# A change to a kernel

A Trainium2 kernel in raw Bass. Each change is traced through the code before it is run; then its result is given, and at the end why.

## The inputs

From the reference program:

~~~python
D_MODEL = 2048
BATCH = 1
SEQ = 256
DEPTH = 1
CHUNK = 64
D_PLE = 256
FOX_HEAD_DIM = 64
FOX_WIDTH = D_MODEL // 2
FOX_HEADS = FOX_WIDTH // FOX_HEAD_DIM
Q_BLOCK = 128
SSD_HEAD_DIM = 64
SSD_WIDTH = D_MODEL // 2
SSD_HEADS = SSD_WIDTH // SSD_HEAD_DIM
SSD_GROUPS = 2
SSD_STATE = 128
SSD_CONV = 4
SSD_CONV_DIM = SSD_WIDTH + 2 * SSD_GROUPS * SSD_STATE
MIX_WIDTH = FOX_WIDTH + SSD_WIDTH
IN_SPLITS = [
    FOX_WIDTH,
    FOX_WIDTH,
    FOX_WIDTH,
    FOX_HEADS,
    SSD_WIDTH,
    SSD_GROUPS * SSD_STATE,
    SSD_GROUPS * SSD_STATE,
    SSD_WIDTH,
    SSD_HEADS,
]
IN_COLS = int(sum(IN_SPLITS))
D_FF = 5632
FFN_CONV = 3
EPS = 1e-6
kernel_name = "hybrid_fox_ssd_convffn_ple"
_drawn_inputs = setup_inputs
def setup_inputs(seed: int = 0) -> dict:
    key = jax.random.key(seed)
    ks = jax.random.split(key, 24)
    f32 = jnp.float32
    def nrm(k, shape, scale):
        return jax.random.normal(k, shape, f32) * scale
    def gain(k, shape):
        return 1.0 + 0.05 * jax.random.normal(k, shape, f32)
    dt0 = jnp.exp(jax.random.uniform(ks[8], (DEPTH, SSD_HEADS), f32,
                                     np.log(1e-3).astype(np.float32), np.log(1e-1).astype(np.float32)))
    dt_bias = dt0 + jnp.log(-jnp.expm1(-dt0))
    return {
        "x": jax.random.normal(ks[0], (BATCH, SEQ, D_MODEL), f32),
        "p": jax.random.normal(ks[1], (DEPTH, BATCH, SEQ, D_PLE), f32),
        "mix_norm_w": gain(ks[2], (DEPTH, D_MODEL)),
        "w_in": nrm(ks[3], (DEPTH, D_MODEL, IN_COLS), D_MODEL ** -0.5),
        "fox_forget_bias": jax.random.uniform(ks[4], (DEPTH, FOX_HEADS), f32, 1.0, 4.0),
        "ssd_conv_w": nrm(ks[5], (DEPTH, SSD_CONV, SSD_CONV_DIM), SSD_CONV ** -0.5),
        "ssd_conv_b": nrm(ks[6], (DEPTH, SSD_CONV_DIM), 0.02),
        "ssd_dt_bias": dt_bias,
        "ssd_A_log": jnp.log(jax.random.uniform(ks[7], (DEPTH, SSD_HEADS), f32, 1.0, 16.0)),
        "ssd_D": gain(ks[9], (DEPTH, SSD_HEADS)),
        "ssd_norm_w": gain(ks[10], (DEPTH, SSD_WIDTH)),
        "w_out": nrm(ks[11], (DEPTH, MIX_WIDTH, D_MODEL), MIX_WIDTH ** -0.5),
        "ffn_norm_w": gain(ks[12], (DEPTH, D_MODEL)),
        "w_gate_up": nrm(ks[13], (DEPTH, D_MODEL, 2 * D_FF), D_MODEL ** -0.5),
        "ffn_conv_w": nrm(ks[14], (DEPTH, FFN_CONV, D_FF), FFN_CONV ** -0.5),
        "ffn_conv_b": nrm(ks[15], (DEPTH, D_FF), 0.02),
        "w_down": nrm(ks[16], (DEPTH, D_FF, D_MODEL), D_FF ** -0.5),
        "ple_norm_w": gain(ks[17], (DEPTH, D_MODEL)),
        "w_ple_gate": nrm(ks[18], (DEPTH, D_MODEL, D_MODEL), D_MODEL ** -0.5),
        "w_ple_proj": nrm(ks[19], (DEPTH, D_PLE, D_MODEL), D_PLE ** -0.5),
        "final_norm_w": gain(ks[20], (D_MODEL,)),
    }
def setup_inputs(seed=0):
    import zlib
    import numpy as np
    out = dict(_drawn_inputs(seed))
    spreads = {}
    factors = {'ssd_conv_b': 3.428, 'ffn_conv_b': 6.964, 'ple_norm_w': 8.0}
    for name, (base, spread) in spreads.items():
        noise = np.random.default_rng([zlib.crc32(name.encode()), seed]).standard_normal(out[name].shape)
        drawn = base * np.exp(spread * noise) if base else spread * noise
        out[name] = __import__('jax').numpy.asarray(drawn.astype(out[name].dtype))
    for name, factor in factors.items():
        out[name] = (out[name] * factor).astype(out[name].dtype)
    return out
~~~

## The kernel

This version passes the check below. Parts that the changes do not touch are left out, as marked.

~~~python
from contextlib import ExitStack
import concourse.bass as bass
from concourse import mybir
F32 = mybir.dt.float32
F32R = mybir.dt.float32r
BF16 = mybir.dt.bfloat16
ALU = mybir.AluOpType
ACT = mybir.ActivationFunctionType
AX_X = mybir.AxisListType.X
P = 128
EPS = 1e-6
MASKED = -1e30
RING = 4
CHUNK = 1024
COLS = 512
MT = COLS // P
# ... lines 17 to 20 left out
def build(nc, x, p, mix_norm_w, w_in, fox_forget_bias, ssd_conv_w, ssd_conv_b, ssd_dt_bias, ssd_A_log,
          ssd_D, ssd_norm_w, w_out, ffn_norm_w, w_gate_up, ffn_conv_w, ffn_conv_b, w_down, ple_norm_w,
          w_ple_gate, w_ple_proj, final_norm_w, out):
    _, T, D = x.shape
    TT = T // P
    KD = D // P
# ... lines 27 to 49 left out
    win_v, wout_v, wgu_v, wdn_v, wpg_v, wpp_v = map(rows, (w_in, w_out, w_gate_up, w_down, w_ple_gate, w_ple_proj))
    class Group:
        def __init__(self, name, view, col, operand, banks, chunks, by_token=False, cols=COLS):
# ... lines 53 to 55 left out
    SET_A, SET_B, SET_C, SET_D = (2, 3), (4, 5), (0, 1), (6, 7)
# ... lines 57 to 60 left out
    for n, c in in_cols:
        banks = lambda: (SET_A, SET_B)[len(in_groups) % 2]
# ... lines 63 to 72 left out
    front = [(g, c) for g in in_groups for c in range(g.chunks)]
# ... lines 74 to 77 left out
    NDN = D // COLS
# ... lines 79 to 93 left out
    with ctx:
        def sb(name, shape, dt=F32):
            return ctx.enter_context(nc.sbuf_tensor(name, shape, dt))
        def sem(name):
            return ctx.enter_context(nc.semaphore(name))
# ... lines 99 to 101 left out
        w_raw = sb("w_raw", [P, RING, CHUNK])
        w_hi, w_lo = sb("w_hi", [P, RING, CHUNK], F32R), sb("w_lo", [P, RING, CHUNK], F32R)
# ... lines 104 to 106 left out
        par_mix = sb("par_mix", [P, KD])
# ... lines 108 to 166 left out
        mix_rows = at("mix_rows", [KD, P], offset=60 * K1)
# ... lines 168 to 170 left out
        bias_tok, a_tok = (at(n, [P, 2 * H], offset=70 * K1 + (12 + i) * 8 * H) for i, n in enumerate(("bias_tok", "a_tok")))
        idle_in = at("idle_in", [P, COLS], BF16, offset=72 * K1)
        mixHi, mixLo = at("mixHi", [P, KD, T], F32R, 0), at("mixLo", [P, KD, T], F32R, 16 * K1)
# ... lines 174 to 180 left out
        gate_x = at("gate_x", [P, TT, COLS], offset=16 * K1)
        pg_sig = at("pg_sig", [P, TT, COLS], offset=20 * K1)
        gain_fin = at("gain_fin", [P, D], offset=24 * K1)
        squares = at("squares", [P, COLS], offset=32 * K1)
        out_ssq = at("out_ssq", [P, TT, NDN], offset=34 * K1)
        last_hi, last_lo = (at(n, [P, KP - 1, CHUNK], F32R, offset=36 * K1 + 4 * CHUNK * (KP - 1) * i)
                            for i, n in enumerate(("last_hi", "last_lo")))
        out_sum, out_root, out_rms = (at(n, [P, TT], offset=34 * K1 + 128 * (i + 1))
                                      for i, n in enumerate(("out_sum", "out_root", "out_rms")))
        unread = at("unread", [P, 1], offset=34 * K1 + 512)
        ps = ctx.enter_context(nc.psum_tensor("ps", [P, 8, 512], F32))
        par_ffn, par_ple = (par[:, 0, i * KD:(i + 1) * KD] for i in range(2))
        o = 2 * KD
        par_ssdn, o = par[:, 0, o:o + WT], o + WT
        par_cb, o = par[:, 0, o:o + CT], o + CT
        par_fb = par[:, 0, o:o + FT]
        par_spans = (o + FT, KC * CT + FT, 2 * FT)
        assert max(par_spans) <= P
        par_cw = [par[:, 1, i * CT:(i + 1) * CT] for i in range(KC)]
# ... lines 200 to 206 stand in the diff
        x_landed = [sem(f"x_landed{j}") for j in range(len(X_PIECES))]
        fd_landed, small_landed, alog_landed = sem("fd_landed"), sem("small_landed"), sem("alog_landed")
        pool_step, consts_made, masks_made = sem("pool_step"), sem("consts_made"), sem("masks_made")
        par_turned, par_copied, p_turned, p_hi_made, p_lo_made = map(
            sem, ("par_turned", "par_copied", "p_turned", "p_hi_made", "p_lo_made"))
        x_turned, x_new = sem("x_turned"), sem("x_new")
        h_hi_made, h_lo_made = sem("h_hi_made"), sem("h_lo_made")
        x_squared, x_summed, root_made, rms_col_made, rms_spread, rms_made = map(
            sem, ("x_squared", "x_summed", "root_made", "rms_col_made", "rms_spread", "rms_made"))
        rms_placed = sem("rms_placed")
        dve_evac = sem("dve_evac")
        part_made, part_added, qk_scaled, qk_landed, conv_first = map(
            sem, ("part_made", "part_added", "qk_scaled", "qk_landed", "conv_first"))
        conv_step, silu_made = sem("conv_step"), sem("silu_made")
        xs_turned, xdt_made, xdt_hi_made, xdt_lo_made = map(sem, ("xs_turned", "xdt_made", "xdt_hi_made", "xdt_lo_made"))
        cb_ready, cb_copied = sem("cb_ready"), sem("cb_copied")
        wfd_hi_made, wfd_lo_made, fd_ready, fd_step, fd_abs, fd_exp, a_exp = map(
            sem, ("wfd_hi_made", "wfd_lo_made", "fd_ready", "fd_step", "fd_abs", "fd_exp", "a_exp"))
        fd_copied, fd_turned, falls_made, falls_turned, cum_made, cum_turned = map(
            sem, ("fd_copied", "fd_turned", "falls_made", "falls_turned", "cum_made", "cum_turned"))
        fox_rows_made, dt_copied = sem("fox_rows_made"), sem("dt_copied")
        d_paired = sem("d_paired")
        ssd_rows_made, ssd_rows_out, falls_bounded = sem("ssd_rows_made"), sem("ssd_rows_out"), sem("falls_bounded")
        q_filled, fox_rows_out, fox_rows_landed = sem("q_filled"), sem("fox_rows_out"), sem("fox_rows_landed")
        spread_landed = [sem(f"spread_landed{s}") for s in range(ROWS_AHEAD)]
        v_hi_made, v_lo_made = sem("v_hi_made"), sem("v_lo_made")
        s_ready, max_made, prob_made, inv_made, prob_normed, prob_turned, prob_hi_made, prob_lo_made = map(
            sem, ("s_ready", "max_made", "prob_made", "inv_made", "prob_normed", "prob_turned", "prob_hi_made", "prob_lo_made"))
        o_ready, y_part_made, y_made = map(sem, ("o_ready", "y_part_made", "y_made"))
        decay_made, m_made, m_hi_made, m_lo_made, yo_ready, yo_part_made, y_summed, ys_made = map(
            sem, ("decay_made", "m_made", "m_hi_made", "m_lo_made", "yo_ready", "yo_part_made", "y_summed", "ys_made"))
        z_scaled, z_made, gated, y_squared, y_sums_made, y_root_made, y_rms_made, y_normed = map(
            sem, ("z_scaled", "z_made", "gated", "y_squared", "y_sums_made", "y_root_made", "y_rms_made", "y_normed"))
        mix_hi_made, mix_lo_made = sem("mix_hi_made"), sem("mix_lo_made")
        ffn_part, ffn_step, ffn_silu, ffn_act, ffn_hi, ffn_lo = map(
            sem, ("ffn_part", "ffn_step", "ffn_silu", "ffn_act", "ffn_hi", "ffn_lo"))
        ffn_out, ffn_gain, gain_fin_landed, stored = map(sem, ("ffn_out", "ffn_gain", "gain_fin_landed", "stored"))
        gate_first, ple_sig, ple_mul, out_added, out_squared, out_gained = map(
            sem, ("gate_first", "ple_sig", "ple_mul", "out_added", "out_squared", "out_gained"))
        out_sum_made, out_root_made, out_rms_made = map(sem, ("out_sum_made", "out_root_made", "out_rms_made"))
        out_final, out_final_act = sem("out_final"), sem("out_final_act")
        block = ctx.enter_context(nc.Block())
        def load_chunk(sp, n, src, q=0):
# ... lines 250 to 255 stand in the diff
            for a in range(2):
                sp.dma_start(w_raw[:, n % RING, a * COLS:(a + 1) * COLS].rearrange("p (b c) -> p b c", b=2),
                             src[:, a, :, :]).then_inc(w_landed[n % RING], 16)
        def landed(n, q):
            in_ffn = n_ffn <= n < n_down
            halves = min(max(n - n_ffn + RING, 0), n_down - n_ffn) // RING
            return w_landed[n % RING], 16 * (n // RING + 1 + halves + q * (2 if in_ffn else 1))
        def parts(n):
            if n_last <= n < n_last + KP - 1:
                return last_hi[:, n - n_last, :], last_lo[:, n - n_last, :]
            return w_hi[:, n % RING, :], w_lo[:, n % RING, :]
        def make_hi(act, n, q=0):
            act.wait_ge(*landed(n, q))
            if RING <= n < n_last:
                act.wait_ge(w_used, n + RING * q - RING + 1)
            elif n >= n_last + KP - 1:
                act.wait_ge(w_used, n_last)
            act.activation(parts(n)[0], w_raw[:, n % RING, :], ACT.Copy).then_inc(w_hi_made, 1)
        def make_lo(dve, n, q=0):
            dve.wait_ge(w_hi_made, n + RING * q + 1)
            hi, lo = parts(n)
            dve.tensor_tensor(lo, w_raw[:, n % RING, :], hi, ALU.subtract).then_inc(w_lo_made, 1)
        def chunk_of(g, c):
            k = CHUNK // g.cols
            return g.view[:, k * c:k * c + k, g.col:g.col + g.cols]
        def multiply_by_pass(pe, n, tiles, bank_of, hi_made, lo_made, turn=None):
            def one_pass(parts_, part):
                for i, k, m, start, stop in tiles:
                    dst = ps[:, bank_of[m // 2], (m % 2) * T:(m % 2) * T + T]
                    mm = pe.matmul(dst, parts_[:, n % RING, i * P:(i + 1) * P], h_parts[:, k, part, :],
                                   start=start and m % 2 == 0 and parts_ is w_hi and part == 0,
                                   stop=stop and parts_ is w_lo, skip_group_check=True)
                return mm
            top_k = max(k for _, k, _, _, _ in tiles)
            pe.wait_ge(*hi_made)
            pe.wait_ge(h_hi_made, top_k + 1)
            one_pass(w_hi, 0)
            pe.wait_ge(h_lo_made, top_k + 1)
            one_pass(w_hi, 1)
            if turn is not None:
                turn()
            pe.wait_ge(*lo_made)
            return one_pass(w_lo, 0)
        def multiply_wide(pe, n, both_of, bank_of, first, last, q=0):
            pe.wait_ge(w_lo_made, n + RING * q + 1)
            tiles = CHUNK // P
            for i in range(tiles):
# ... lines 303 to 307 left out
                mm = pe.matmul(ps[:, bank_of[m], :], hi, both.rearrange("p b t -> p (b t)"),
                               start=False, stop=last and k == tiles // len(bank_of) - 1, skip_group_check=True)
            return mm.then_inc(w_used, 1)
        def pair_tiles(first, last):
            return [(kk, m, first and kk == 0, last and kk == 1) for kk in range(2) for m in range(MT)]
        WIDE_BANKS = ((0, 1, 2, 3), (4, 5, 6, 7))
        def turned_x(norm, k):
            if norm == 0:
                bank, turn = X_BANKS[(k // 2) % len(X_BANKS)], k // 2
            else:
                bank = (OUT_SETS, DOWN_SETS)[norm - 1][k // MT][k % MT // 2]
                turn = KD // 2 + NDN * (norm - 1) + k // MT
            return ps[:, bank, k % 2 * T:(k % 2 + 1) * T], turn + 1
        def multiply_group(pe, n, g, c, only=(0, 1)):
# ... lines 322 to 325 left out
            pe.wait_ge(w_lo_made, n + 1)
            order = [(kk, t) for t in range(TT) for kk in range(2)] if last else [(kk, t) for kk in range(2) for t in range(TT)]
            for i, (kk, t) in enumerate(order):
# ... lines 329 to 335 left out
                mm = pe.matmul(dst, b, hi, start=False, stop=last and kk == 1)
                if g.name[:2] == "pg" and last and i == 1:
                    mm.then_inc(gate_first, 1)
            if n < n_last or (last and only == (1,)):
                mm.then_inc(w_used, 1)
        evacuated = {"q0": (dve_evac, 1)} | {n: (part_added, i + 1) for i, n in enumerate(wide_names)}
        evacuated |= {f"v{i}": (v_lo_made, TT * (i + 1)) for i in range(2)}
        NORM = KD // 2
# ... lines 344 to 355 left out
        def wait_banks(pe, name, banks):
# ... lines 357 to 451 left out
        TURN_BANK, SPARE_BANK = 6, 7
        X_BANKS = (0, 1, 6, 7)
        XS_BANKS = (0, 1, 6, 7)
        groups = {g.name: g for g in in_groups + out_groups}
        s_bank = lambda h: S_BANKS[h % 3]
        @block.sync
        def _(sp):
            as_rows = lambda a: a.rearrange("(r p) -> r p", p=P)
            x_v = x[0].rearrange("(t p) n -> p t n", p=P)
# ... lines 461 to 469 stand in the diff
            load_chunk(sp, RING + 1, chunk_of(*front[RING + 1]))
            sp.dma_start(ptok[:, :, :], p[0, 0].rearrange("(t p) c -> p t c", p=P)).then_inc(p_landed, 16)
            sp.dma_start(bias_tok[:, 0:H], fox_forget_bias[0:1, :].to_broadcast([P, H])).then_inc(small_landed, 16)
            sp.dma_start(bias_tok[:, H:2 * H], ssd_dt_bias[0:1, :].to_broadcast([P, H])).then_inc(small_landed, 16)
            sp.dma_start(a_tok[:, H:2 * H], ssd_A_log[0:1, :].to_broadcast([P, H])).then_inc(alog_landed, 16)
            sp.dma_start(d_all[:, :], ssd_D[0:1, :].to_broadcast([P, H])).then_inc(small_landed, 16)
            load_chunk(sp, RING + 2, chunk_of(*front[RING + 2]))
            def param_rows(dst_tile, at_row, src, n):
                sp.dma_start(par_rows[at_row:at_row + n, dst_tile, :], as_rows(src)).then_inc(par_landed, 16)
            row = 0
            for src, n in ((ffn_norm_w[0], KD), (ple_norm_w[0], KD),
# ... lines 481 to 483 left out
            load_chunk(sp, RING + 3, chunk_of(*front[RING + 3]))
            for i in range(KC):
                param_rows(1, i * CT, ssd_conv_w[0, i], CT)
            load_chunk(sp, RING + 4, chunk_of(*front[RING + 4]))
# ... lines 488 to 490 left out
            for n in range(RING + 5, len(front)):
                load_chunk(sp, n, chunk_of(*front[n]))
            gu = wgu_v.rearrange("p k (a n) -> p k a n", a=2)
            for j in range(2):
                for k in range(KU):
                    load_unit_chunk(sp, n_ffn + j * KU + k, gu[:, 2 * k:2 * k + 2, :, j * 2 * P:(j + 1) * 2 * P])
            with sp.Fori(0, NU // 2 - 1) as i:
                for j in range(2):
                    for k in range(KU):
                        load_unit_chunk(sp, n_ffn + (2 + j) * KU + k,
                                        gu[:, 2 * k:2 * k + 2, :, bass.ds(i * (4 * P) + (2 + j) * 2 * P, 2 * P)],
                                        i * (2 * KU // RING))
            for g in range(NDN):
                n0 = n_down + g * KDN
                cols = slice(g * COLS, (g + 1) * COLS)
                for c in range(2):
                    load_chunk(sp, n0 + c, wdn_v[:, 2 * c:2 * c + 2, cols])
                with sp.Fori(0, KDN // RING) as q:
                    for j in range(RING):
                        load_chunk(sp, n0 + 2 + j, wdn_v[:, bass.ds(q * (2 * RING) + 2 * (2 + j), 2), cols], q)
            for i, (g, c) in enumerate(tail):
                load_chunk(sp, n_ple + i, chunk_of(g, c))
                if i == RING:
                    sp.dma_start(gain_fin[:, :], final_norm_w.rearrange("(a n) -> a n", a=1).to_broadcast([P, D])).then_inc(gain_fin_landed, 16)
            out_v = out[0].rearrange("(t p) n -> p t n", p=P)
            for t in range(TT):
                for i in range(NDN // 2):
                    for finished, j in ((out_final, NDN // 2 + i), (out_final_act, i)):
                        sp.wait_ge(finished, t * (NDN // 2) + i + 1)
                        cols = slice(j * COLS, (j + 1) * COLS)
                        sp.dma_start(out_v[:, t, cols], xtok[:, t, cols]).then_inc(stored, 16)
            sp.wait_ge(stored, 16 * TT * NDN)
        @block.gpsimd
        def _(pool):
# ... lines 525 to 555 left out
            with nc.allow_non_contiguous_dma(reason="the forget and dt columns of w_in are 16 wide"):
                pool.wait_ge(w_lo_made, 3)
                pool.dma_start(w_fd[:, :, 0:H], win_v[:, :, c_f:c_f + H]).then_inc(fd_landed, 16)
                pool.dma_start(w_fd[:, :, H:2 * H], win_v[:, :, c_dt:c_dt + H]).then_inc(fd_landed, 16)
# ... lines 560 to 577 left out
            def ferry(name):
                i, tile = qk_names.index(name), MT * int(name[1]) + 2 * "ab".index(name[-1])
# ... lines 580 to 585 left out
                for e, dst in enumerate((qE, qO) if name[0] == "q" else (kE, kO)):
                    r, at_ = slice(e * HD, (e + 1) * HD), q_place[e](tile) if name[0] == "q" else tile
# ... lines 588 to 603 left out
                if b > 0:
                    linked()
                    link(pool.tensor_tensor(sumsq[:, :, :], sumsq[:, :, :], sq[:, :, :], ALU.add))
            linked()
            pool.tensor_tensor(sumsq[:, 0, :], sumsq[:, 0, :], sumsq[:, 1, :], ALU.add).then_inc(y_squared, 1)
        @block.tensor
        def _(pe):
            def keep_busy(times):
# ... lines 612 to 618 stand in the diff
            def turn_x(b):
                for j, (first, _) in enumerate(X_PIECES):
                    if b == first:
                        pe.wait_ge(x_landed[j], 16)
                if b >= len(X_BANKS):
                    pe.wait_ge(h_lo_made, 2 * (b - len(X_BANKS)) + 2)
                for kk in range(2):
                    for t in range(TT):
                        k = 2 * b + kk
# ... lines 628 to 645 stand in the diff
                    turn_x(early + 1)
            def turn_par():
                pe.wait_ge(par_landed, 16 * 12)
                pe.wait_ge(h_lo_made, KD)
                for i, r in enumerate(par_spans):
                    mm = pe.transpose(ps[:, 1, i * P:i * P + r], par_rows[0:r, i, :], ident[0:r, 0:r])
                mm.then_inc(par_turned, 1)
            def turn_p():
                pe.wait_ge(p_landed, 16)
                pe.wait_ge(h_lo_made, KD)
                for kk in range(2):
                    for t in range(TT):
                        mm = pe.transpose(ps[:, 0, kk * T + t * P:kk * T + t * P + P],
                                          ptok[:, t, kk * P:(kk + 1) * P], ident[:, :])
                mm.then_inc(p_turned, 1)
            def spread_rms(norm, bank):
                pe.wait_ge(rms_col_made, norm + 1)
                for t in range(TT):
                    mm = pe.matmul(ps[:, bank, t * P:(t + 1) * P], rms_col[:, t:t + 1].to_broadcast([P, P]), ident[:, :],
                                   start=True, stop=True, skip_group_check=True)
                mm.then_inc(rms_spread, 1)
            def spread_placed(norm, bank):
# ... lines 668 to 673 left out
            def turn_columns(i, banks, new):
                pe.wait_ge(x_new, new)
                for m in range(MT):
                    for t in range(TT):
                        k = MT * i + m
                        mm = pe.transpose(ps[:, banks[m // 2], m % 2 * T + t * P:m % 2 * T + (t + 1) * P],
                                          xtok[:, t, k * P:(k + 1) * P], ident[:, :])
                mm.then_inc(x_turned, 1)
# ... lines 682 to 685 left out
            def fd():
                pe.wait_ge(wfd_lo_made, 1)
                for k in range(KD):
                    pe.matmul(ps[0:4 * H, TURN_BANK, 0:T], w_fd_parts[:, k, :], hHi[:, k, :],
                              start=k == 0, stop=False, skip_group_check=True)
                    mm = pe.matmul(ps[0:2 * H, TURN_BANK, 0:T], w_fd_parts[:, k, 0:2 * H], hLo[:, k, :],
                                   start=False, stop=k == KD - 1, skip_group_check=True)
                mm.then_inc(fd_ready, 1)
            def turn_fd():
                pe.wait_ge(fd_copied, 1)
                for t in range(TT):
                    mm = pe.matmul(ps[:, SPARE_BANK, t * 2 * H:(t + 1) * 2 * H], fd_raw[:, t * P:(t + 1) * P], sel_f[0:4 * H, :],
                                   start=True, stop=True, skip_group_check=True)
                mm.then_inc(fd_turned, 1)
            def turn_falls():
                pe.wait_ge(falls_made, 1)
                for t in range(TT):
                    mm = pe.transpose(ps[0:2 * H, SPARE_BANK, T + t * P:T + (t + 1) * P], fdt[:, 5, t, :], ident[:, :])
                mm.then_inc(falls_turned, 1)
            def cums():
                pe.wait_ge(cum_made, 1)
                for t in range(TT):
                    mm = pe.transpose(ps[:, SPARE_BANK, P + t * 2 * H:P + (t + 1) * 2 * H],
                                      cum[:, t * P:(t + 1) * P], ident[0:2 * H, 0:2 * H])
                mm.then_inc(cum_turned, 1)
            def cb(g):
# ... lines 712 to 716 left out
                for s, l0, width, dst in ((0, 0, T, 0), (1, P, P, T)):
                    mm = pe.matmul(ps[:, SPARE_BANK, dst:dst + width], bcT[:, g, s * P:(s + 1) * P],
                                   bcT[:, G + g, l0:l0 + width], start=True, stop=True, skip_group_check=True)
                mm.then_inc(cb_ready, 1)
            STATE_ORDER = ((probT_hi, 2 * HD, 1), (probT_lo, HD, 1), (probT_lo, HD, 0), (probT_hi, 2 * HD, 0))
            VALUE_ORDER = ((probT_hi, 2 * HD, 0), (probT_hi, 2 * HD, 1), (probT_lo, HD, 1), (probT_lo, HD, 0))
            def fox(i):
                if 2 <= i < H + 2:
# ... lines 725 to 728 left out
                    for b in range(3):
                        mm = pe.transpose(ps[:, TURN_BANK, b * P:(b + 1) * P], prob[:, h % 2, b * P:(b + 1) * P], ident[:, :])
                    mm.then_inc(prob_turned, 1)
                if i >= 3:
# ... lines 733 to 738 left out
                    for n, (probs, width, t) in enumerate(VALUE_ORDER):
                        a, b, dst = ((0, T, 0), (T, 3 * P, P))[t]
                        mm = pe.matmul(ps[0:width, s_bank(h + 1), dst:T], v_parts[:, t, h, 0:width], probs[:, h % 2, a:b],
                                       start=n == 0, stop=n >= 2, skip_group_check=True)
                    mm.then_inc(o_ready, 1)
# ... lines 744 to 761 left out
            def ssd(i):
                if i >= 2:
# ... lines 764 to 769 left out
                    for n, (m, width, t) in enumerate(STATE_ORDER):
                        a, b, dst = ((0, T, 0), (T, 3 * P, P))[t]
                        mm = pe.matmul(ps[0:width, s_bank(h), dst:T], xdt_parts[:, t, h, 0:width], m[:, h % 2, a:b],
                                       start=n == 0, stop=n in (1, 3), skip_group_check=True)
                    mm.then_inc(yo_ready, 1)
            def turn_xs(half):
# ... lines 776 to 782 left out
                for t in range(TT):
                    for j in range(WT // 2):
                        mm = pe.transpose(ps[:, XS_BANKS[TT * half + t], j * P:(j + 1) * P],
                                          xsT[:, WT // 2 * half + j, t * P:(t + 1) * P], ident[:, :])
                    mm.then_inc(xs_turned, 1)
# ... lines 788 to 793 left out
            for n, (g, c) in enumerate(front):
                if c == 0:
                    wait_banks(pe, g.name, g.banks)
# ... lines 797 to 812 left out
            for j in range(2):
                for k in range(KU):
                    if j == 0:
# ... lines 816 to 818 left out
                        pe.wait_ge(h_lo_made, KD + 2 * k + 2)
# ... lines 820 to 834 left out
            for g in range(NDN):
                n0 = n_down + g * KDN
                def chunk(j):
                    n = n0 + j
                    first, last = j == 0, j == KDN - 1
                    pe.wait_ge(w_lo_made, n + 1)
                    order = [(kk, t) for t in range(TT) for kk in range(2)] if last else [(kk, t) for kk in range(2) for t in range(TT)]
                    for kk, t in order:
                        a, b = (o_[:, 2 * j + kk, t * P:(t + 1) * P] for o_ in (actHi, actLo))
                        hi, lo = (w[:, n % RING, kk * COLS:(kk + 1) * COLS] for w in (w_hi, w_lo))
                        dst = ps[:, DOWN_SETS[g][t], :]
                        pe.matmul(dst, a, hi, start=first and kk == 0, stop=False)
                        pe.matmul(dst, a, lo, start=False, stop=False)
                        mm = pe.matmul(dst, b, hi, start=False, stop=last and kk == 1)
                    return mm.then_inc(w_used, 1)
# ... lines 850 to 858 left out
            for n, (g, c) in enumerate(tail):
# ... lines 860 to 870 left out
                if g.name == "pg0":
                    pe.wait_ge(h_lo_made, 2 * KD + 2 * c + 2)
                multiply_group(pe, n_ple + n, g, c, (0, 1) if i < NDN - 1 or g.name[:2] == "pp" else (0,))
                if n == TURN_AFTER - 1:
                    turn_down(NDN - 1)
            for n, (g, c) in enumerate(tail):
                if n >= len(tail) - GROUP and g.name[:2] == "pg":
                    multiply_group(pe, n_ple + n, g, c, (1,))
        @block.scalar
        def _(act):
            def copy(dst, src, scale=1.0):
                return act.activation(dst, src, ACT.Copy, scale=scale)
            def make_h(norm, k, gain):
                source, turn = turned_x(norm, k)
                act.wait_ge(x_turned, turn)
                copy(hHi[:, k, :], source, gain[:, k:k + 1]).then_inc(h_hi_made, 1)
            def square_columns(norm, i):
                for t in range(TT):
                    done_ = TT + NDN * TT * (norm - 1) + TT * i + t
                    act.wait_ge(x_new, NDN * TT * (norm - 1) + TT * i + t + 1)
                    act.wait_ge(x_squared, done_)
                    act.activation(sq[:, :, :], xtok[:, t, i * COLS:(i + 1) * COLS], ACT.Square,
                                   accum_out=x_ssq[:, norm - 1, t, i:i + 1]).then_inc(x_squared, 1)
            def root_x(norm):
                if norm == 0:
                    act.wait_ge(x_squared, TT)
                    act.wait_ge(tables_loaded, 1)
                else:
                    act.wait_ge(x_summed, norm)
                act.activation(root[:, T:T + TT], x_sum[:, norm, :], ACT.Sqrt, bias=eps[:, :], scale=1.0 / D).then_inc(root_made, 1)
# ... lines 901 to 904 left out
            def leave_v(g):
                act.wait_ge(w_used, done[g.name] + 1)
                half = int(g.name[1])
                heads = slice(half * H // 2, (half + 1) * H // 2)
                for t in range(TT):
                    act.activation(v_parts[:, t, heads, 0:HD], ps[:, g.banks[t], :].rearrange("p (h d) -> p h d", d=HD),
                                   ACT.Copy, scale=rms_col[:, t:t + 1]).then_inc(v_hi_made, 1)
            def leave_z(b):
                act.wait_ge(z_scaled, b + 1)
                tiles = zT[:, 2 * b:2 * b + 2, :]
                act.activation(tiles, tiles, ACT.Silu).then_inc(z_made, 1)
            def take_part(g):
                i = wide_names.index(g.name)
                act.wait_ge(w_used, done[g.name] + 1)
                if i >= 2:
                    act.wait_ge(*part_freed[wide_names[i - 2]])
                copy(part_of(g)[:, :, :], ps[:, g.banks[0]:g.banks[0] + 2, T:2 * T]).then_inc(part_made, 1)
# ... lines 922 to 929 left out
            def turn_xs(half):
                heads = slice(half * H // 2, (half + 1) * H // 2)
                for t in range(TT):
                    act.wait_ge(xdt_made, TT * half + t + 1)
                    copy(xdt_parts[:, t, heads, 0:HD],
                         xdt[:, t, half * COLS:(half + 1) * COLS].rearrange("p (h d) -> p h d", d=HD)).then_inc(xdt_hi_made, 1)
            def p_hi():
                act.wait_ge(p_turned, 1)
                copy(pHi[:, :, :], ps[:, 0, :]).then_inc(p_hi_made, 1)
# ... lines 939 to 953 left out
            def fox(i):
                if 2 <= i < H + 2:
# ... lines 956 to 959 left out
                    copy(probT_hi[:, h % 2, :], ps[:, TURN_BANK, 0:3 * P]).then_inc(prob_hi_made, 1)
                if i >= 3:
# ... lines 962 to 965 left out
                    copy(y_part[:, h % 2, :], ps[HD:2 * HD, s_bank(h + 1), 0:T]).then_inc(y_part_made, 1)
# ... lines 967 to 974 left out
            def ssd(i):
                if 1 <= i < H + 1:
# ... lines 977 to 980 left out
                    copy(mT_hi[:, h % 2, :], mT[:, h % 2, :]).then_inc(m_hi_made, 1)
                if i >= 2:
# ... lines 983 to 986 left out
                    copy(y_part[:, h % 2, :], ps[HD:2 * HD, s_bank(h), 0:T]).then_inc(yo_part_made, 1)
                if i < H:
# ... lines 989 to 995 left out
                    for t, (a, b) in enumerate(((0, T), (T, 3 * P))):
# ... lines 997 to 1000 left out
            def split_fox(b):
                act.wait_ge(y_made, H)
                copy(mixHi[:, 2 * b:2 * b + 2, :], y_foxT[:, 2 * b:2 * b + 2, :]).then_inc(mix_hi_made, 1)
# ... lines 1004 to 1006 left out
            def split_ssd(b):
                act.wait_ge(y_normed, 2 * b + 2)
                copy(mixHi[:, WT + 2 * b:WT + 2 * b + 2, :], xsT[:, 2 * b:2 * b + 2, :]).then_inc(mix_hi_made, 1)
            def leave_out(i):
                square_columns(1, i)
            def turn_out(i):
                for k in range(MT * i, MT * (i + 1)):
                    make_h(1, k, par_ffn)
            def leave_down(g):
                square_columns(2, g)
            def turn_down(g):
                for k in range(MT * g, MT * (g + 1)):
                    make_h(2, k, par_ple)
            steps = dict(take_part=take_part, conv_first=conv_first_tap, leave_v=leave_v, leave_z=leave_z, stats0=stats0, fd=fd, fox=fox, ssd=ssd, turn_xs=turn_xs,
                         conv_silu=conv_silu, split_fox=split_fox, gate_norm=gate_norm, split_ssd=split_ssd, leave_out=leave_out, turn_out=turn_out)
            act.dma_start(mix_rows[:, :], mix_norm_w[0].rearrange("(r p) -> r p", p=P)).then_inc(gain_landed, 16)
            act.wait_ge(consts_made, 4)
# ... lines 1024 to 1039 stand in the diff
                    root_x(0)
                    act.wait_ge(fd_landed, 32)
                    copy(w_fd_parts[:, :, 0:2 * H], w_fd[:, :, :]).then_inc(wfd_hi_made, 1)
                run(act_after, n, steps)
            def ffn_unit_part(u, half, unit_end):
                act.wait_ge(w_used, unit_end)
                act.wait_ge(ffn_out, u + 1)
                for part, a in ((sumsq, 0), (sq, 2)):
                    b = WIDE_BANKS[half][a]
                    copy(part[:, :, :], ps[:, b:b + 2, T:2 * T]).then_inc(ffn_part, 1)
# ... lines 1050 to 1052 left out
            def ffn_unit_hi(u):
                act.wait_ge(ffn_act, u + 1)
                dst = actHi[:, 2 * u:2 * u + 2, :] if isinstance(u, int) else actHi[:, bass.ds(u * 2, 2), :]
                copy(dst, gate_out[:, :, :]).then_inc(ffn_hi, 1)
# ... lines 1057 to 1095 left out
            def ple_sigmoid(i, only=(0, 1)):
                for t in only:
# ... lines 1098 to 1100 left out
                    else:
                        act.wait_ge(w_used, n_ple + GROUP * (i + 1) if i < NDN - 1 else n_last + 1)
# ... lines 1103 to 1106 left out
            def square(i, t):
# ... lines 1108 to 1110 left out
                act.activation(squares[:, :], xtok[:, t, i * COLS:(i + 1) * COLS], ACT.Square,
# ... lines 1112 to 1126 left out
            for t in range(TT):
# ... lines 1128 to 1132 left out
                act.activation(out_root[:, t:t + 1], out_sum[:, t:t + 1], ACT.Sqrt, bias=eps[:, :], scale=1.0 / D).then_inc(out_root_made, 1)
                act.wait_ge(out_gained, TT * (NDN - 1))
                act.wait_ge(out_rms_made, t + 1)
                for i in range(NDN // 2):
                    piece = xtok[:, t, i * COLS:(i + 1) * COLS]
                    copy(piece, piece, out_rms[:, t:t + 1]).then_inc(out_final_act, 1)
                if t == 0:
                    act.activation(unread[:, :], eps[:, :], ACT.Sigmoid).then_inc(tables_loaded, 1)
        @block.vector
        def _(dve):
            def make_h(norm, k, gain):
                dve.wait_ge(h_hi_made, norm * KD + k // 2 * 2 + 2)
                dve.scalar_tensor_tensor(hLo[:, k, :], turned_x(norm, k)[0], gain[:, k:k + 1], hHi[:, k, :],
                                         ALU.mult, ALU.subtract).then_inc(h_lo_made, 1)
            def add_columns(i, banks):
                for t in range(TT):
                    cols = xtok[:, t, i * COLS:(i + 1) * COLS]
                    dve.tensor_tensor(cols, ps[:, banks[t], :], cols, ALU.add).then_inc(x_new, 1)
            def sum_columns(norm):
                dve.wait_ge(x_squared, TT + NDN * TT * norm)
                dve.reduce_sum(x_sum[:, norm, :], x_ssq[:, norm - 1, :, :], AX_X).then_inc(x_summed, 1)
            def invert_root(norm):
                dve.wait_ge(root_made, norm + 1)
                dve.reciprocal(rms_col[:, :], root[:, T:T + TT]).then_inc(rms_col_made, 1)
            def place_rms(norm):
                dve.wait_ge(rms_col_made, norm + 1)
# ... lines 1159 to 1161 left out
            def copy_rms(norm, bank):
                dve.wait_ge(rms_spread, norm + 1)
# ... lines 1164 to 1166 left out
                dve.wait_ge(rms_made, norm + 1)
# ... lines 1168 to 1178 left out
            def leave_q0():
                dve.wait_ge(w_used, done["q0"] + 1)
                for b in range(2):
                    for e, q in enumerate((qE, qO)):
                        r, k = slice(e * HD, (e + 1) * HD), q_place[e](2 * b)
                        ins = dve.scalar_tensor_tensor(q[r, k:k + 2, :], pair(groups["q0"].banks[b])[r], HD ** -0.5,
                                                       rms[r, :, :], ALU.mult, ALU.mult)
                ins.then_inc(dve_evac, 1)
            def take_part(g):
# ... lines 1188 to 1190 left out
                dve.tensor_tensor(part[:, :, :], ps[:, g.banks[0]:g.banks[0] + 2, 0:T], part[:, :, :], ALU.add).then_inc(part_added, 1)
# ... lines 1192 to 1209 left out
            def stats0():
                dve.wait_ge(p_hi_made, 1)
                dve.tensor_tensor(pLo[:, :, :], pair(0), pHi[:, :, :], ALU.subtract).then_inc(p_lo_made, 1)
# ... lines 1213 to 1276 left out
            def leave_v(g):
                half = int(g.name[1])
                heads = slice(half * H // 2, (half + 1) * H // 2)
                for t in range(TT):
                    dve.wait_ge(v_hi_made, TT * half + t + 1)
                    dve.scalar_tensor_tensor(v_parts[:, t, heads, HD:2 * HD], ps[:, g.banks[t], :].rearrange("p (h d) -> p h d", d=HD),
                                             rms_col[:, t:t + 1], v_parts[:, t, heads, 0:HD],
                                             ALU.mult, ALU.subtract).then_inc(v_lo_made, 1)
            def fox(i):
# ... lines 1286 to 1303 left out
                if 2 <= i < H + 2:
                    h = i - 2
                    dve.wait_ge(prob_hi_made, h + 1)
                    dve.tensor_tensor(probT_lo[:, h % 2, :], ps[:, TURN_BANK, 0:3 * P], probT_hi[:, h % 2, :],
                                      ALU.subtract).then_inc(prob_lo_made, 1)
# ... lines 1309 to 1314 left out
            def ssd(i):
                if 1 <= i < H + 1:
                    h = i - 1
                    dve.wait_ge(m_hi_made, h + 1)
                    dve.tensor_tensor(mT_lo[:, h % 2, :], mT[:, h % 2, :], mT_hi[:, h % 2, :], ALU.subtract).then_inc(m_lo_made, 1)
# ... lines 1320 to 1337 left out
            def turn_xs(half):
# ... lines 1339 to 1350 left out
                for t in range(TT):
                    dve.wait_ge(xdt_hi_made, TT * half + t + 1)
                    dve.tensor_tensor(xdt_parts[:, t, heads, HD:2 * HD], by_head(xdt[:, t, cols]), xdt_parts[:, t, heads, 0:HD],
                                      ALU.subtract).then_inc(xdt_lo_made, 1)
            def split_fox(b):
                dve.wait_ge(mix_hi_made, b + 1)
                dve.tensor_tensor(mixLo[:, 2 * b:2 * b + 2, :], y_foxT[:, 2 * b:2 * b + 2, :], mixHi[:, 2 * b:2 * b + 2, :],
                                  ALU.subtract).then_inc(mix_lo_made, 1)
            def gate_mul(b):
                dve.wait_ge(ys_made, WT)
                dve.wait_ge(z_made, b + 1)
                tiles = slice(2 * b, 2 * b + 2)
                dve.tensor_tensor(xsT[:, tiles, :], xsT[:, tiles, :], zT[:, tiles, :], ALU.mult).then_inc(gated, 1)
# ... lines 1364 to 1371 left out
            def split_ssd(b):
                dve.wait_ge(mix_hi_made, WT // 2 + b + 1)
                dve.tensor_tensor(mixLo[:, WT + 2 * b:WT + 2 * b + 2, :], xsT[:, 2 * b:2 * b + 2, :],
                                  mixHi[:, WT + 2 * b:WT + 2 * b + 2, :], ALU.subtract).then_inc(mix_lo_made, 1)
            def leave_out(i):
                dve.wait_ge(w_used, done[f"o{i}"] + 1)
                add_columns(i, OUT_SETS[i])
            def turn_out(i):
                for k in range(MT * i, MT * (i + 1)):
                    make_h(1, k, par_ffn)
            def leave_down(g):
                dve.wait_ge(w_used, n_down + (g + 1) * KDN)
                add_columns(g, DOWN_SETS[g])
            def turn_down(g):
                for k in range(MT * g, MT * (g + 1)):
                    make_h(2, k, par_ple)
            def turn_par():
                dve.wait_ge(par_turned, 1)
                for i, r in enumerate(par_spans):
# ... lines 1391 to 1393 left out
                         cumulate=cumulate, make_row=make_row,
                         cums=cums, cb=cb, conv_taps=conv_taps, fox=fox, ssd=ssd, turn_xs=turn_xs,
                         leave_v=leave_v, split_fox=split_fox, gate_mul=gate_mul, gate_norm=gate_norm,
                         scale_ssd=scale_ssd, split_ssd=split_ssd,
                         leave_out=leave_out, turn_out=turn_out)
            dve.memset(idle_in[:, :], 0.0).then_inc(idle_in_made, 1)
            dve.wait_ge(gain_turned, 1)
# ... lines 1401 to 1416 stand in the diff
                    dve.wait_ge(wfd_hi_made, 1)
                    dve.tensor_tensor(w_fd_parts[:, :, 2 * H:4 * H], w_fd[:, :, :], w_fd_parts[:, :, 0:2 * H],
                                      ALU.subtract).then_inc(wfd_lo_made, 1)
                run(dve_after, n, steps)
            def ffn_unit_conv(u, half, b):
                reg = not isinstance(u, int)
                ch = lambda t, e: t[:, bass.ds(u * 2 + e, 1)] if reg else t[:, 2 * u + e:2 * u + e + 1]
                base = u * GATE_STEPS
                buf = gate_in[:, b, :, :]
                banks = WIDE_BANKS[half]
                dve.wait_ge(ffn_part, u * 2 + 1)
                dve.tensor_tensor(buf[:, :, 4:4 + T], ps[:, banks[0]:banks[0] + 2, 0:T], sumsq[:, :, :],
# ... lines 1429 to 1446 left out
            def ffn_unit_act(u, half):
                banks = WIDE_BANKS[half]
                dve.wait_ge(ffn_part, u * 2 + 2)
                dve.tensor_tensor(up[:, :, :], ps[:, banks[2]:banks[2] + 2, 0:T], sq[:, :, :], ALU.add).then_inc(ffn_out, 1)
# ... lines 1451 to 1455 left out
            def ffn_unit_lo(u):
                dve.wait_ge(ffn_hi, u + 1)
                sl = slice(2 * u, 2 * u + 2) if isinstance(u, int) else bass.ds(u * 2, 2)
                dve.tensor_tensor(actLo[:, sl, :], gate_out[:, :, :], actHi[:, sl, :], ALU.subtract).then_inc(ffn_lo, 1)
            def ffn_steps(k, u, half, unit_end):
                if k == U_IN:
                    dve.wait_ge(w_used, unit_end)
# ... lines 1463 to 1515 left out
            def ple_gain(i, t):
# ... lines 1517 to 1520 left out
                dve.tensor_tensor(cols, cols, gain_fin[:, i * COLS:(i + 1) * COLS], ALU.mult).then_inc(out_gained, 1)
# ... lines 1522 to 1569 left out
~~~

## The check

Each version is built for the chip and then run in the instruction-level simulator with its race detector on. The run must end, and the outputs must be finite and agree with the reference within bounds. A version can fail by a data race, a semaphore race, a deadlock, NaN or inf, wrong values, a read of memory that it has not written, or a refusal by the build. The simulator fills memory that was never written with NaN and refuses most reads of bytes that still belong to an earlier tile.

## Change 1, to the kernel above

~~~diff
--- before.py
+++ after.py
@@ -200,7 +200,8 @@
         par_fw = [par[:, 1, KC * CT:KC * CT + FT], par[:, 2, 0:FT], par[:, 2, FT:2 * FT]]
         w_landed = [sem(f"w_landed{s}") for s in range(RING)]
         w_hi_made, w_lo_made, w_used = sem("w_hi_made"), sem("w_lo_made"), sem("w_used")
-        first_landed, first_hi_made, first_lo_made = map(sem, ("first_landed", "first_hi_made", "first_lo_made"))
+        first_landed = [sem(f"first_landed{n}") for n in range(2)]
+        first_hi_made, first_lo_made = sem("first_hi_made"), sem("first_lo_made")
         gain_landed, gain_turned, gain_copied = sem("gain_landed"), sem("gain_turned"), sem("gain_copied")
         par_landed, p_landed = sem("par_landed"), sem("p_landed")
         tables_loaded, idle_in_made = sem("tables_loaded"), sem("idle_in_made")
@@ -250,6 +251,12 @@
             if n >= RING:
                 sp.wait_ge(w_lo_made, n + RING * q - RING + 1)
             sp.dma_start(w_raw[:, n % RING, :].rearrange("p (a c) -> p a c", a=src.shape[1]), src).then_inc(w_landed[n % RING], 16)
+        HALVED = 2
+        w_halves = (slice(0, COLS), slice(COLS, CHUNK))
+        def load_halves(sp, n):
+            col = front[n][0].col
+            for kk, signal in enumerate((first_landed[n], w_landed[n])):
+                sp.dma_start(w_raw[:, n, w_halves[kk]], win_v[:, 2 * n + kk, col:col + COLS]).then_inc(signal, 16)
         def load_unit_chunk(sp, n, src, q=0):
             if n >= RING:
                 sp.wait_ge(w_lo_made, n + RING * q - RING + 1)
@@ -461,9 +468,8 @@
             for j, (a, b) in enumerate(X_PIECES):
                 cols = slice(2 * a * P, 2 * b * P)
                 sp.dma_start(xtok[:, :, cols], x_v[:, :, cols]).then_inc(x_landed[j], 16)
-                if j == 0:
-                    sp.dma_start(w_raw[:, 0, 0:COLS], win_v[:, 0, front[0][0].col:front[0][0].col + COLS]).then_inc(first_landed, 16)
-                    sp.dma_start(w_raw[:, 0, COLS:CHUNK], win_v[:, 1, front[0][0].col:front[0][0].col + COLS]).then_inc(w_landed[0], 16)
+                if j < HALVED:
+                    load_halves(sp, j)
                 elif j < RING:
                     load_chunk(sp, j, chunk_of(*front[j]))
             load_chunk(sp, RING, chunk_of(*front[RING]))
@@ -612,7 +618,7 @@
                 for _ in range(times):
                     pe.matmul(ps[:, 5, :], idle_in[:, 0:P], idle_in[:, :], start=True, stop=True)
             pe.wait_ge(idle_in_made, 1)
-            keep_busy(4)
+            keep_busy(6)
             pe.wait_ge(consts_made, 4)
             pe.wait_ge(gain_landed, 16)
             pe.transpose(ps[:, 4, 0:KD], mix_rows[:, :], ident[0:KD, 0:KD]).then_inc(gain_turned, 1)
@@ -628,18 +634,23 @@
                         mm = pe.transpose(ps[:, X_BANKS[b % len(X_BANKS)], kk * T + t * P:kk * T + t * P + P],
                                           xtok[:, t, k * P:(k + 1) * P], ident[:, :])
                 mm.then_inc(x_turned, 1)
+            keep_busy(1)
+            turn_x(0)
             keep_busy(2)
-            turn_x(0)
-            keep_busy(4)
             def multiply_q0(c):
                 g = front[c][0]
                 tiles = [(i, 2 * c + kk, m, first, last) for i, (kk, m, first, last) in
                          enumerate(pair_tiles(c == 0, c == g.chunks - 1))]
-                if c == 0:
-                    multiply_by_pass(pe, 0, tiles[:MT], g.banks, (first_hi_made, 1), (first_lo_made, 1), lambda: turn_x(1))
-                    multiply_by_pass(pe, 0, tiles[MT:], g.banks, (w_hi_made, 1), (w_lo_made, 1)).then_inc(w_used, 1)
+                early = (None, None, 4, 6)[c] if c < 4 else None
+                if c < HALVED:
+                    multiply_by_pass(pe, c, tiles[:MT], g.banks, (first_hi_made, c + 1), (first_lo_made, c + 1))
+                    if c == 0:
+                        turn_x(1)
+                    multiply_by_pass(pe, c, tiles[MT:], g.banks, (w_hi_made, c + 1), (w_lo_made, c + 1),
+                                     (lambda: turn_x(2)) if c == 1 else None).then_inc(w_used, 1)
+                    if c == 1:
+                        turn_x(3)
                     return
-                early = (None, 2, 4, 6)[c] if c < 4 else None
                 multiply_by_pass(pe, c, tiles, g.banks, (w_hi_made, c + 1), (w_lo_made, c + 1),
                                  early and (lambda: turn_x(early))).then_inc(w_used, 1)
                 if early:
@@ -1024,16 +1035,25 @@
             copy(root[:, 0:1], eps[:, :]).then_inc(tables_loaded, 1)
             act.wait_ge(gain_copied, 1)
             for n in range(len(front)):
-                if n < NORM:
-                    for k in (2 * n, 2 * n + 1):
-                        make_h(0, k, par_mix)
-                if n == 0:
-                    act.wait_ge(first_landed, 16)
-                    copy(w_hi[:, 0, 0:COLS], w_raw[:, 0, 0:COLS]).then_inc(first_hi_made, 1)
-                    act.wait_ge(w_landed[0], 16)
-                    copy(w_hi[:, 0, COLS:CHUNK], w_raw[:, 0, COLS:CHUNK]).then_inc(w_hi_made, 1)
+                if n < HALVED:
+                    if n > 0:
+                        make_h(0, 2 * n, par_mix)
+                        make_h(0, 2 * n + 1, par_mix)
+                    act.wait_ge(first_landed[n], 16)
+                    copy(w_hi[:, n, w_halves[0]], w_raw[:, n, w_halves[0]]).then_inc(first_hi_made, 1)
+                    if n == 0:
+                        make_h(0, 0, par_mix)
+                        make_h(0, 1, par_mix)
+                    act.wait_ge(w_landed[n], 16)
+                    copy(w_hi[:, n, w_halves[1]], w_raw[:, n, w_halves[1]]).then_inc(w_hi_made, 1)
                 else:
+                    if n != HALVED and n < NORM:
+                        make_h(0, 2 * n, par_mix)
+                        make_h(0, 2 * n + 1, par_mix)
                     make_hi(act, n)
+                    if n == HALVED:
+                        make_h(0, 2 * n, par_mix)
+                        make_h(0, 2 * n + 1, par_mix)
                 if n in SQUARE_X_AT:
                     square_x(SQUARE_X_AT.index(n))
                 if n == NORM - 1:
@@ -1401,16 +1421,16 @@
             dve.tensor_copy(par_mix[:, :], ps[:, 4, 0:KD]).then_inc(gain_copied, 1)
             dve.wait_ge(gain_copied, 1)
             for n in range(len(front)):
-                if n < NORM:
-                    for k in (2 * n, 2 * n + 1):
-                        make_h(0, k, par_mix)
-                if n == 0:
-                    dve.wait_ge(first_hi_made, 1)
-                    dve.tensor_tensor(w_lo[:, 0, 0:COLS], w_raw[:, 0, 0:COLS], w_hi[:, 0, 0:COLS], ALU.subtract).then_inc(first_lo_made, 1)
-                    dve.wait_ge(w_hi_made, 1)
-                    dve.tensor_tensor(w_lo[:, 0, COLS:CHUNK], w_raw[:, 0, COLS:CHUNK], w_hi[:, 0, COLS:CHUNK],
-                                      ALU.subtract).then_inc(w_lo_made, 1)
+                if n < HALVED:
+                    for kk, (hi_made, lo_made) in enumerate(((first_hi_made, first_lo_made), (w_hi_made, w_lo_made))):
+                        make_h(0, 2 * n + kk, par_mix)
+                        dve.wait_ge(hi_made, n + 1)
+                        half = w_halves[kk]
+                        dve.tensor_tensor(w_lo[:, n, half], w_raw[:, n, half], w_hi[:, n, half], ALU.subtract).then_inc(lo_made, 1)
                 else:
+                    if n < NORM:
+                        for k in (2 * n, 2 * n + 1):
+                            make_h(0, k, par_mix)
                     make_lo(dve, n)
                 if n == NORM:
                     invert_root(0)
~~~

### Trace

1. Hunks in order.
 - Semaphores: `first_landed` becomes a list of two; `first_hi_made` and `first_lo_made` stay single.
 - New `HALVED = 2`, `w_halves`, `load_halves`: two DMAs per chunk into `w_raw[:, n, ...]`, signalling `first_landed[n]`, then `w_landed[n]`.
 - SP: pieces 0 and 1 are each followed by `load_halves`; pieces 2 and 3 by `load_chunk`.
 - PE: `keep_busy` 4 to 6, then 1, `turn_x(0)`, 2; all write bank 5.
 - PE `multiply_q0`: chunks 0 and 1 go in halves; `turn_x(1)`, `(2)`, `(3)` are placed by hand.
 - ACT: order of `make_h` and weight copies for n = 0, 1, 2.
 - DVE: for n = 0, 1 the `hLo` tile and the weight half alternate.

2. Do the loads carry the right data? `chunk_of` gives `g.view[:, k * c:k * c + k, ...]` with k = 1024/512 = 2, so chunk 1 of q0 is rows 2 and 3. `load_halves(sp, 1)` reads `win_v[:, 2 * n + kk, col:col + COLS]`, rows 2 and 3, into columns 0–511 and 512–1023 of slot 1. The tiles of `pair_tiles` are ordered kk then m, so i = 0..3 read columns 0–511 with k = 2c, and i = 4..7 the rest with k = 2c+1. The match requires `front[1]` to be q0's chunk 1; `front` begins with the chunks of each group of `in_groups` in turn, and `NORM = KD // 2` = 8 fits eight chunks.

3. Can the semaphore counts go wrong? `w_landed[1]` now gets 16 from the second half only. Nothing else touches it until chunk 5. `landed(5, 0)` asks for 16*(5//4+1) = 32: halves is min(max(5 - n_ffn + 4, 0), ...)//4 = 0 if n_ffn lies far beyond, as it must with all of `front` before it. So 16 + 16 meets 32. `first_landed[0]` and `[1]` each get one DMA and one wait for 16. The DMA page of the Trainium skill warns that two in-flight DMAs sharing a semaphore make a partial count meaningless; separate entries avoid exactly that. Chunk 5 is issued after `w_lo_made` 2, which follows ACT's wait on `w_landed[1]`, so the 16 is met by one DMA only.

4. Is slot 1 refilled while somebody still reads half 0? `load_chunk(sp, RING + 1, ...)` waits for `w_lo_made` 2. On DVE, the half-0 subtract (incrementing `first_lo_made`) precedes the half-1 subtract (incrementing `w_lo_made`). The PSUM page describes the VectorE and ScalarE queues as strict FIFO, and the increments fire on completion, so count 2 covers both reads by DVE. ACT's read of half 0 is covered by DVE's `dve.wait_ge(hi_made, n + 1)` on `first_hi_made` 2, and its read of half 1 by `w_hi_made` 2. Closed.

5. Is `w_hi`/`w_lo` slot 1 rewritten early? `make_hi(act, 5)` waits for `w_used` n-RING+1 = 2. PE increments once per chunk: the second by-pass of c = 0 and of c = 1 each carries `.then_inc(w_used, 1)`, while the first by-pass carries none. Count 2 follows every chunk-1 matmul, and those followed `first_lo_made` 2 and `w_lo_made` 2, hence DVE's reads of `w_hi`. `make_lo(5)` waits for `w_hi_made` 6, itself after `w_used` 2.

6. Deadlock, first trip. SP has no wait before these loads. PE does `turn_x(0)` after `x_landed[0]`: `x_turned` = 1. ACT n = 0: `first_landed[0]`, copy, `first_hi_made` = 1; then `make_h(0, 0)` and `(0, 1)` need `x_turned` 1, giving `h_hi_made` = 2; then `w_landed[0]`, `w_hi_made` = 1. DVE: `make_h(0, 0)` waits for 0 + 0 + 2 = 2, met; `h_lo_made` = 1; `first_hi_made` 1, so `first_lo_made` = 1; `make_h(0, 1)`, `h_lo_made` = 2; `w_hi_made` 1, `w_lo_made` = 1. PE half 0 needs `first_hi_made` 1, `h_hi_made` 1, `h_lo_made` 1, `first_lo_made` 1: all reachable. Then `turn_x(1)` gives `x_turned` 2. Half 1 needs `w_hi_made` 1, `h_hi_made` 2, `h_lo_made` 2, `w_lo_made` 1. Closed.

7. Second trip. ACT n = 1 first needs `x_turned` 2 for k = 2, 3; PE issues that turn between the halves of chunk 0, waiting on nothing of n = 1 except its x piece. Then `h_hi_made` = 4, `first_hi_made` = 2, `w_hi_made` = 2. DVE k = 2 waits for 4, then `first_lo_made` = 2, k = 3, `w_lo_made` = 2. PE half 0 needs first counts 2 and h counts 3. Half 1 needs `w_hi_made` 2 and h counts 4, runs `turn_x(2)`, waits for `w_lo_made` 2, then `turn_x(3)`.

8. Third and fourth trips. ACT n = 2: `make_hi` gives `w_hi_made` 3, then k = 4, 5 need `x_turned` 3, from `turn_x(2)`, which needs nothing from n = 2. DVE k = 4 waits for `h_hi_made` 6, then `make_lo(2)` for `w_hi_made` 3. PE c = 2 runs `turn_x(4)` (`h_lo_made` 2), then `turn_x(5)` (4). ACT n = 3 needs `x_turned` 4, given after c = 1. PE c = 3 runs `turn_x(6)` (6) after its own wait for `h_lo_made` 8, then `turn_x(7)` (8). For n = 4 ACT needs `x_turned` 5 (from c = 2) and `w_used` 1.
 Last trip n = 7: k = 14, 15 need `x_turned` 8, given after c = 3. Turns 0..7 each occur once and in order. No cycle.

9. PSUM bank conflicts? x tiles use banks 0, 1, 6, 7 for b = 0..3. DVE reads a bank only after both ACT copies of that pair: `h_hi_made` at `k // 2 * 2 + 2`; ACT's next copy is from another bank. PE writes bank 0 again at b = 4 after `h_lo_made` 2, the last reader. The interleaved weight copies touch SBUF only. q0 takes SET_A (2, 3) when `in_groups` is empty, and `keep_busy` writes bank 5, whereas DVE's gain copy reads bank 4. The three engines stay apart.

10. Accumulation flags: `start` needs `first` (c = 0, kk = 0), m even, `w_hi`, part 0: one clear per bank, for m = 0 and m = 2. The odd m lands on cleared bits and overwrites. Chunk 1's two calls have `start` false throughout. The transposes between them go to other banks, so no q0 bits are cleared. `stop` is only for c = 7, kk = 1.

11. Legality and leftovers. The new operands have the forms of the removed ones: 2-D DMA slices, F32 to F32R copies, subtracts in SBUF. `HALVED` and `w_halves` are defined in `build` before the engine bodies. `if early: turn_x(early + 1)` is skipped for None. One semaphore is added. The bodies of `wait_banks`, `square_x` and the front loop of PE are left out; none of the printed lines makes them depend on the moved order.

12. Weighing: no fault found. The riskiest new access is the refill of `w_raw` slot 1 by chunk 5 over a half read under a different semaphore; `sp.wait_ge(w_lo_made, n + RING * q - RING + 1)` together with DVE's `dve.wait_ge(hi_made, n + 1)` closes it. The forecast is that the version passes.

Verdict before the run: it passes the check (chance of passing: 94 in 100).

### Result

The version passed the check.

## Why change 1 passed

A near version failed with a data race:

~~~text
PsumBankConflict: PSUM bank conflict (core 0): Activation READ(ps) and the earlier PE WRITE(ps) both use PSUM bank 0, partitions 0-31, and nothing orders them: the earlier instruction is PE instruction #12 and engine Activation is only synchronized with PE instructions through #10.
Prior Instruction I-1125 :  PE Matmult out=[dt.float32@ps_set+384:[[4096, 128], [1, 128]]] in=[dt.float32@ident_set:[[128, 128], [1, 128]], dt.float32@xtok_set+2176:[[4096, 128], [1, 128]]] start_tensor_calc=True stop_tensor_calc=True is_transpose=True tile_size=(128, 128) tile_position=(0, 0)  update:S[x_turned]++1
[cut]
~~~

From that version to this one (the hunks that bear on the fault; 5 others are left out):

~~~diff
--- before.py
+++ after.py
@@ -633,6 +634,4 @@
                         mm = pe.transpose(ps[:, X_BANKS[b % len(X_BANKS)], kk * T + t * P:kk * T + t * P + P],
                                           xtok[:, t, k * P:(k + 1) * P], ident[:, :])
-                    if b == 0 and kk == 0:
-                        mm.then_inc(first_turned, 1)
                 mm.then_inc(x_turned, 1)
             keep_busy(1)
@@ -643,11 +642,13 @@
                 tiles = [(i, 2 * c + kk, m, first, last) for i, (kk, m, first, last) in
                          enumerate(pair_tiles(c == 0, c == g.chunks - 1))]
-                early = (1, 2, 4, 6)[c] if c < 4 else None
+                early = (None, None, 4, 6)[c] if c < 4 else None
                 if c < HALVED:
                     multiply_by_pass(pe, c, tiles[:MT], g.banks, (first_hi_made, c + 1), (first_lo_made, c + 1))
+                    if c == 0:
+                        turn_x(1)
                     multiply_by_pass(pe, c, tiles[MT:], g.banks, (w_hi_made, c + 1), (w_lo_made, c + 1),
-                                     lambda: turn_x(early)).then_inc(w_used, 1)
-                    if c > 0:
-                        turn_x(early + 1)
+                                     (lambda: turn_x(2)) if c == 1 else None).then_inc(w_used, 1)
+                    if c == 1:
+                        turn_x(3)
                     return
                 multiply_by_pass(pe, c, tiles, g.banks, (w_hi_made, c + 1), (w_lo_made, c + 1),
@@ -1036,8 +1037,14 @@
             for n in range(len(front)):
                 if n < HALVED:
-                    for kk, (arrived, made) in enumerate(((first_landed, first_hi_made), (w_landed[n], w_hi_made))):
-                        make_h(0, 2 * n + kk, par_mix)
-                        act.wait_ge(arrived, 16 * (n + 1) if kk == 0 else 16)
-                        copy(w_hi[:, n, w_halves[kk]], w_raw[:, n, w_halves[kk]]).then_inc(made, 1)
+                    if n > 0:
+                        make_h(0, 2 * n, par_mix)
+                        make_h(0, 2 * n + 1, par_mix)
+                    act.wait_ge(first_landed[n], 16)
+                    copy(w_hi[:, n, w_halves[0]], w_raw[:, n, w_halves[0]]).then_inc(first_hi_made, 1)
+                    if n == 0:
+                        make_h(0, 0, par_mix)
+                        make_h(0, 1, par_mix)
+                    act.wait_ge(w_landed[n], 16)
+                    copy(w_hi[:, n, w_halves[1]], w_raw[:, n, w_halves[1]]).then_inc(w_hi_made, 1)
                 else:
                     if n != HALVED and n < NORM:
~~~

The change interleaves x turns, `hHi`/`hLo` evacuation and half-chunk copies, so the easy break is a bank shared by PE and a reader. Both column tiles of a turn sit in one bank: `turned_x` gives bank `X_BANKS[(k // 2) % len(X_BANKS)]`, so k = 0 and k = 1 share bank 0. In this version ACT's `make_h` waits `act.wait_ge(x_turned, turn)`, and `x_turned` rises only on the last transpose of the turn, after both tiles are written. DVE in turn waits for `norm * KD + k // 2 * 2 + 2`, so it reads only after both ACT copies of the pair.

The near version signalled `first_turned` after kk = 0 of turn 0 and let ACT read for k = 0 on it. That wait is not printed, but the message bears it out: #12 is the last of the turn's four transposes, so #10 is kk = 0, t = 1, which carried `first_turned`. PE could then still be transposing kk = 1 into the same bank. The message shows this: an Activation read of bank 0 against the Matmult at `ps_set+384`, with ACT synchronized only through #10 while the write is #12. Offset 384 is kk = 1, t = 1 (256 + 128), the transpose that carries `x_turned`. The rule is the PSUM page's: two engines may not use one bank and quadrant at once, whatever the columns.

On a chip. No chip run of this version is shown, and a pass in the simulator leaves that open.

The trace in hindsight. The forecast was right. Step 9 decided it: it names banks 0, 1, 6, 7 for the turns, DVE's wait at `k // 2 * 2 + 2`, and `h_lo_made` 2 before bank 0 is rewritten. The PE-to-ACT side, where the near version broke, is closed by steps 6 to 8, which run `x_turned` turn by turn.

Recounted: `landed(5, 0)` is 32, the refill of slot 1 waits for `w_lo_made` 2, `make_hi(act, 5)` for `w_used` 2, and the turns 0 to 7 each occur once.



Steps 2 and 9 infer the make-up of `front` and q0's banks from partly omitted lines; step 11 says that `wait_banks`, `square_x` and PE's front loop are left out. The pass settles these for the simulator only.

To carry over. When transposes or evacuations are split more finely, check that each reader's wait follows the last write of every tile in that PSUM bank, not only of the tile it reads, and that two reading engines of one bank are ordered too.
